# A change to a kernel

A Trainium2 kernel in Tile. Each change is traced through the code before it is run; then its result is given, and at the end why.

## The inputs

From the reference program:

~~~python
D_MODEL = 1024
BATCH = 1
SEQ = 256
DEPTH = 2
MIX_WIDTH = D_MODEL
CONV_WIDTH = MIX_WIDTH // 2
CONV_GROUPS = 4
CONV_WIN = 31
DN_WIDTH = MIX_WIDTH - CONV_WIDTH
DN_HEADS = 4
DN_HEAD_DIM = DN_WIDTH // DN_HEADS
SHORT_CONV = 4
CHUNK = 64
D_FF_DENSE = 2816
N_EXPERTS = 8
TOP_K = 2
D_FF_EXPERT = 3584
N_DENSE = (DEPTH + 1) // 2
N_MOE = DEPTH // 2
DEEPNORM_ALPHA = (2 * DEPTH) ** 0.25
DEEPNORM_BETA = (8 * DEPTH) ** -0.25
LN_EPS = 1e-5
RMS_EPS = 1e-6
L2_EPS = 1e-6
IN_SIZES = (CONV_WIDTH, CONV_WIDTH, DN_WIDTH, DN_WIDTH, DN_WIDTH, DN_WIDTH, DN_HEADS, DN_HEADS)
IN_COLS = sum(IN_SIZES)
IN_SPLITS = tuple(int(s) for s in np.cumsum(IN_SIZES)[:-1])
kernel_name = "hybrid_conformer_deltanet_deepnorm_moe"
_drawn_inputs = setup_inputs
def setup_inputs(seed: int = 0) -> dict:
    key = jax.random.key(seed)
    ks = jax.random.split(key, 24)
    f32 = jnp.float32
    nrm = lambda k, shape, scale: jax.random.normal(k, shape, f32) * scale
    dt = jnp.exp(jax.random.uniform(ks[8], (DEPTH, DN_HEADS), f32, np.log(1e-3), np.log(1e-1)))
    return {
        "x": nrm(ks[0], (BATCH, SEQ, D_MODEL), 1.0),
        "w_in": nrm(ks[1], (DEPTH, D_MODEL, IN_COLS), D_MODEL ** -0.5),
        "conv_dw_w": nrm(ks[2], (DEPTH, CONV_WIN, CONV_WIDTH), CONV_WIN ** -0.5),
        "conv_dw_b": nrm(ks[3], (DEPTH, CONV_WIDTH), 0.02),
        "conv_ln_g": 1.0 + nrm(ks[4], (DEPTH, CONV_WIDTH), 0.02),
        "conv_ln_b": nrm(ks[5], (DEPTH, CONV_WIDTH), 0.02),
        "short_conv_w": nrm(ks[6], (DEPTH, SHORT_CONV, 3 * DN_WIDTH), SHORT_CONV ** -0.5),
        "a_log": jnp.log(jax.random.uniform(ks[7], (DEPTH, DN_HEADS), f32, 1.0, 16.0)),
        "dt_bias": dt + jnp.log(-jnp.expm1(-dt)),
        "out_norm_g": 1.0 + nrm(ks[9], (DEPTH, DN_HEAD_DIM), 0.02),
        "w_out": nrm(ks[10], (DEPTH, MIX_WIDTH, D_MODEL), MIX_WIDTH ** -0.5 * DEEPNORM_BETA),
        "ln_mix_g": 1.0 + nrm(ks[11], (DEPTH, D_MODEL), 0.02),
        "ln_mix_b": nrm(ks[12], (DEPTH, D_MODEL), 0.02),
        "ffn_w_gate": nrm(ks[13], (N_DENSE, D_MODEL, D_FF_DENSE), D_MODEL ** -0.5),
        "ffn_w_up": nrm(ks[14], (N_DENSE, D_MODEL, D_FF_DENSE), D_MODEL ** -0.5),
        "ffn_w_down": nrm(ks[15], (N_DENSE, D_FF_DENSE, D_MODEL), D_FF_DENSE ** -0.5 * DEEPNORM_BETA),
        "router_w": nrm(ks[16], (N_MOE, D_MODEL, N_EXPERTS), D_MODEL ** -0.5),
        "moe_w_gate": nrm(ks[17], (N_MOE, N_EXPERTS, D_MODEL, D_FF_EXPERT), D_MODEL ** -0.5),
        "moe_w_up": nrm(ks[18], (N_MOE, N_EXPERTS, D_MODEL, D_FF_EXPERT), D_MODEL ** -0.5),
        "moe_w_down": nrm(ks[19], (N_MOE, N_EXPERTS, D_FF_EXPERT, D_MODEL), D_FF_EXPERT ** -0.5 * DEEPNORM_BETA),
        "ln_ffn_g": 1.0 + nrm(ks[20], (DEPTH, D_MODEL), 0.02),
        "ln_ffn_b": nrm(ks[21], (DEPTH, D_MODEL), 0.02),
    }
def setup_inputs(seed=0):
    import zlib
    import numpy as np
    out = dict(_drawn_inputs(seed))
    spreads = {}
    factors = {'conv_dw_b': 4.045, 'conv_ln_g': 5.105, 'conv_ln_b': 5.693, 'out_norm_g': 8.0}
    for name, (base, spread) in spreads.items():
        noise = np.random.default_rng([zlib.crc32(name.encode()), seed]).standard_normal(out[name].shape)
        drawn = base * np.exp(spread * noise) if base else spread * noise
        out[name] = __import__('jax').numpy.asarray(drawn.astype(out[name].dtype))
    for name, factor in factors.items():
        out[name] = (out[name] * factor).astype(out[name].dtype)
    return out
~~~

## The kernel

This version passes the check below. Parts that the changes do not touch are left out, as marked.

~~~python
from contextlib import ExitStack
import concourse.bass as bass
import concourse.tile as tile
from concourse import mybir
from concourse._compat import with_exitstack
F32 = mybir.dt.float32
F32R = mybir.dt.float32r
BF16 = mybir.dt.bfloat16
I32 = mybir.dt.int32
U32 = mybir.dt.uint32
AF = mybir.ActivationFunctionType
OP = mybir.AluOpType
PSUM = bass.MemoryType.PSUM
P = 128
T = 256
D = 1024
KD = 8
NH = 4
CT = 4
CW = 31
NE = 8
FF = 2816
FE = 3584
ALPHA = 4.0 ** 0.25
LEVELS = (16, 32, 64)
NPOOL = ((12, 11), (12, 11))
ORDER = (('k', 'log', 'v', 'kk', 'q', 'c0', 'inv', 'c1'), ('k', 'log', 'v', 'kk', 'inv', 'q', 'c0', 'c1'))
GROUPS = {"c0": (0, 1), "c1": (2, 3), "k": (4, 5), "q": (6, 7), "v": (8, 9)}
LO = ('NNNMMMNNMDMMNNDD', 'NMNNNNNNDDMNNNDD')
DN_FIRST = True
RAW_BUFS = 7
RAW2 = 7
HL_BUFS = 4
C_ID, C_TRIU, C_STRIU, C_IOTA, C_NEGA, C_NEGL, C_MASK = 0, 128, 256, 384, 512, 640, 768
C_B16 = C_MASK + 128 * len(LEVELS)
C_M16, C_EYE4, C_N = C_B16 + 128, C_B16 + 256, C_B16 + 384
S_DWW, S_DWB, S_LNG, S_LNB, S_SCW, S_ALOG, S_DTB = 0, 124, 128, 132, 136, 184, 188
S_N = 192
@with_exitstack
def tile_hybrid_trunk(ctx: ExitStack, tc: tile.TileContext, A: dict, out: bass.AP, stop=None):
    nc = tc.nc
    pe, act, dve, pool = nc.tensor, nc.scalar, nc.vector, nc.gpsimd
    const = ctx.enter_context(tc.tile_pool(name="const", bufs=1))
    mixers = ExitStack()
    ctx.callback(mixers.close)
    mconst = mixers.enter_context(tc.tile_pool(name="mconst", bufs=1, side="right"))
    stream = ctx.enter_context(tc.tile_pool(name="stream", bufs=2))
    acts = ctx.enter_context(tc.tile_pool(name="acts", bufs=1))
    tiny = ctx.enter_context(tc.tile_pool(name="tiny", bufs=2))
    banks = ctx.enter_context(tc.tile_pool(name="banks", bufs=1, space=PSUM))
    class Psum:
        def __init__(self, **use):
            self.use = use
        def tile(self, shape, dt, name):
            tag = self.use[name]
            return banks.tile(shape, dt, name=name, tag=tag, bufs=4 if tag == "a" else 2)
    ones = const.tile([P, P], F32, name="ones")
    dve.memset(ones, 1.0)
    hold = {}
    xT = stream.tile([P, KD, T], F32, name="xT", tag="raw", bufs=RAW_BUFS)
    for i in range(2):
        nc.sync.dma_start(xT[:, 4 * i:4 * i + 4], A["xt"][:, 4 * i:4 * i + 4])
    cst = stream.tile([P, C_N], F32, name="cst", tag="raw", bufs=RAW_BUFS)
    small = mconst.tile([P, 2, S_N], F32, name="small")
    wlog = stream.tile([P, 3, KD, NE], F32, name="wlog", tag="raw", bufs=RAW_BUFS)
    xs = acts.tile([P, 2, D], F32, name="xs")
    ong = mconst.tile([P, 2, P], F32, name="ong")
    ahead = []
    def fetch(g):
        raw = stream.tile([P, 2048], F32, name="raw", bufs=RAW_BUFS)
        nc.sync.dma_start(raw, A["win"][0, g])
        ahead.append(raw)
# ... lines 73 to 82 left out
    keep = const.tile([P, 4, P], F32, name="keep")
    dve.tensor_copy(keep, cst[:, 0:4 * P].rearrange("p (a c) -> p a c", a=4))
    ident, triu, striu, iota = [keep[:, i] for i in range(4)]
    maskb = mconst.tile([P, len(LEVELS) + 3, P], BF16, name="maskb")
# ... lines 87 to 89 left out
    ident_a = const.tile([P, P], F32, name="ident_a")
    dve.tensor_scalar(ident_a, ident, ALPHA, None, op0=OP.mult)
    identb = mconst.tile([P, P], BF16, name="identb")
    dve.tensor_copy(identb, ident)
    negm = mconst.tile([P, 2, NH, P], BF16, name="negm")
    for i, c in enumerate((C_NEGA, C_NEGL)):
        dve.tensor_copy(negm[:, i], cst[:, c:c + P][:, None, :].to_broadcast([P, NH, P]))
    xTh = acts.tile([P, KD, T], F32R, name="xTh")
    xTl = acts.tile([P, KD, T], F32R, name="xTl")
# ... lines 99 to 103 left out
    def split_small(name, src, shape):
        h = mconst.tile(shape, F32R, name=name + "h")
        l = mconst.tile(shape, F32R, name=name + "l")
        dve.tensor_copy(h, src)
        dve.tensor_tensor(l, src, h.bitcast(F32), op=OP.subtract)
        return h, l
    wlh, wll = split_small("wlog", wlog[:, 0:2], [P, 2, KD, NE])
    rwt = const.tile([P, KD, NE], F32, name="rwt")
# ... lines 112 to 115 left out
    nega = mconst.tile([P, 2, NH], F32, name="nega")
    act.activation(nega, small[:, :, S_ALOG:S_ALOG + NH], AF.Exp)
    dve.tensor_scalar(nega, nega, -2.0, None, op0=OP.mult)
    def load_w(ap):
        n = hold.get("count", 0)
        hold["count"] = n + 1
        if n < len(ahead):
            return ahead[n]
        if "extra" in hold and n % (RAW_BUFS + RAW2) >= RAW_BUFS:
            raw = hold["extra"].tile([P, 2048], F32, name="raw2", bufs=RAW2)
        else:
            raw = stream.tile([P, 2048], F32, name="raw", bufs=RAW_BUFS)
        nc.sync.dma_start(raw, ap)
        return raw
    def split_half(raw, i, eng):
        eng = pool if eng == "P" else dve
        hi = stream.tile([P, 1024], F32R, name="whi", bufs=HL_BUFS)
        low = stream.tile([P, 1024], F32R, name="wlo", bufs=HL_BUFS)
        src = raw[:, i * 1024:(i + 1) * 1024]
        act.activation(hi, src, AF.Copy)
        eng.tensor_tensor(low, src, hi.bitcast(F32), op=OP.subtract)
        return hi, low
    def halves(ap, eng):
        raw = load_w(ap)
        for i in range(2):
            if eng == "N" or (eng == "M" and i):
                yield i, raw[:, i * 1024:(i + 1) * 1024], None
            else:
                yield i, *split_half(raw, i, eng)
    def stats(parts):
        st = tiny.tile([P, 2, 6], F32, name="ln_st")
        for n, p in enumerate(parts):
            dve.bn_stats(st[:, n], p)
        mv = tiny.tile([P, 2], F32, name="ln_mv")
        dve.bn_aggr(mv, st[:, 0:len(parts)])
        v = tiny.tile([P, 1], F32, name="ln_v")
        w = tiny.tile([P, 1], F32, name="ln_w")
        y = tiny.tile([P, 1], F32, name="ln_y")
        t = tiny.tile([P, 1], F32, name="ln_t")
# ... lines 155 to 158 left out
        for _ in range(3):
# ... lines 160 to 162 left out
    def rsqrt(v, n, tag):
        y = tiny.tile([P, n], F32, name="rs_y" + tag)
        t = tiny.tile([P, n], F32, name="rs_t" + tag)
        dve.tensor_scalar(t.bitcast(I32), v.bitcast(I32), 1, None, op0=OP.logical_shift_right)
        dve.tensor_scalar(y.bitcast(I32), t.bitcast(I32), -1.0, float(0x5F3759DF), op0=OP.mult, op1=OP.add)
        for _ in range(3):
            dve.tensor_tensor(t, y, y, op=OP.mult)
            dve.scalar_tensor_tensor(t, t, -0.5, v, op0=OP.mult, op1=OP.mult)
            dve.scalar_tensor_tensor(y, t, 1.5, y, op0=OP.add, op1=OP.mult)
        return y
    def prod3(ps, ah, al, bh, bl, start, stop):
        pe.matmul(ps, ah, bh, start=start, stop=False, skip_group_check=True)
        pe.matmul(ps, ah, bl, start=False, stop=False, skip_group_check=True)
        pe.matmul(ps, al, bh, start=False, stop=stop, skip_group_check=True)
    def prodw(ps, xh, xl, xf, wh, wl, start, stop, weights_still=False):
        if wl is None:
            a, b = (wh, xf) if weights_still else (xf, wh)
            pe.matmul(ps, a, b, start=start, stop=stop, skip_group_check=True)
        elif weights_still:
            prod3(ps, wh, wl, xh, xl, start, stop)
        else:
            prod3(ps, xh, xl, wh, wl, start, stop)
    def load_gb(g, b, l, own=None):
        if own is None:
            t = stream.tile([P, 2, D], F32, name="lngb", tag="raw", bufs=RAW_BUFS)
        else:
            t = own.tile([P, 2, D], F32, name="lngb", tag="raw2", bufs=RAW2)
        for i, s in enumerate((g, b)):
            nc.sync.dma_start(t[:, i], bass.AP(tensor=s.tensor, offset=s.offset + l * D, ap=[[0, P], [1, D]]))
        return t
    def residual(tb, rs):
        for n in range(2):
            pe.matmul(rs[n], ident_a, xs[:, tb, n * 512:(n + 1) * 512], start=True, stop=False, skip_group_check=True)
    def ln_apply(tb, rs, gb):
        mean, rstd = stats(rs)
        hs = [slice(hf * 512, (hf + 1) * 512) for hf in range(2)]
        for hf in range(2):
            dve.scalar_tensor_tensor(xs[:, tb, hs[hf]], rs[hf], mean, gb[:, 0, hs[hf]], op0=OP.subtract, op1=OP.mult)
        for hf in range(2):
            dve.scalar_tensor_tensor(xs[:, tb, hs[hf]], xs[:, tb, hs[hf]], rstd, gb[:, 1, hs[hf]], op0=OP.mult, op1=OP.add)
    def ln_out(acc, gb):
        st = tiny.tile([P, 2, 2, 6], F32, name="lo_st")
        mv = tiny.tile([P, 2, 2], F32, name="lo_mv")
        v = tiny.tile([P, 2], F32, name="lo_v")
        hs = [slice(hf * 512, (hf + 1) * 512) for hf in range(2)]
        for hf in range(2):
            for tb in range(2):
                dve.bn_stats(st[:, tb, hf], acc[:, tb, hs[hf]])
        for tb in range(2):
            dve.bn_aggr(mv[:, tb], st[:, tb])
        dve.tensor_scalar(v, mv[:, :, 1], 1e-5, None, op0=OP.add)
        rstd = rsqrt(v, 2, "o")
        for tb in range(2):
            for h in hs:
                dve.scalar_tensor_tensor(acc[:, tb, h], acc[:, tb, h], mv[:, tb, 0:1], gb[:, 0, h], op0=OP.subtract, op1=OP.mult)
        for tb in range(2):
            for h in hs:
                dve.scalar_tensor_tensor(acc[:, tb, h], acc[:, tb, h], rstd[:, tb:tb + 1], gb[:, 1, h], op0=OP.mult, op1=OP.add)
                nc.sync.dma_start(out[tb][:, h], acc[:, tb, h])
    def ln_turn(tb, psum, split=True, whole=None):
        for hf in range(2):
            pt = psum.tile([P, 4, P], F32, name="tr")
            for k in range(4):
                pe.transpose(pt[:, k], xs[:, tb, (hf * 4 + k) * P:(hf * 4 + k + 1) * P], ident)
            dst = (slice(None), slice(hf * 4, hf * 4 + 4), slice(tb * P, tb * P + P))
            if not split:
                if hf:
                    dve.tensor_copy(hold["xTf"][dst], pt)
                else:
                    act.activation(hold["xTf"][dst], pt, AF.Copy)
                continue
            act.activation(xTh[dst], pt, AF.Copy)
            if whole is not None:
                act.activation(whole[dst], pt, AF.Copy)
            dve.tensor_tensor(xTl[dst], pt, xTh[dst].bitcast(F32), op=OP.subtract)
    def rowlogits(pl_, psum, wh, wl, name):
        pl = psum.tile([NE, T], F32, name="sm")
        for k in range(KD):
            prod3(pl, wh[:, k], wl[:, k], xTh[:, k], xTl[:, k], k == 0, k == KD - 1)
        ls = pl_.tile([NE, T], F32, name=name + "_ls")
        dve.tensor_copy(ls, pl)
        pt = psum.tile([P, 2, NE], F32, name="sm")
        for tb in range(2):
            pe.transpose(pt[:, tb], ls[:, tb * P:(tb + 1) * P], ident[:NE, :NE])
        lg = pl_.tile([P, 2, NE], F32, name=name + "_lg")
        dve.tensor_copy(lg, pt)
        return lg
    def mixer(l):
        with ExitStack() as late:
            mb = late.enter_context(tc.tile_pool(name="mixb", bufs=1, side="right"))
            early = ExitStack()
            ma = early.enter_context(tc.tile_pool(name="mixa", bufs=1))
            class mx:
                @staticmethod
                def tile(shape, dt, name, tag=None, bufs=1):
                    tag = tag or name
                    return (mb if tag in ("Lm", "kT", "vT", "cv", "cp") else ma).tile(shape, dt, name=name, tag=tag, bufs=bufs)
            psum = Psum(sm="a", tr="a", mm="b", ca="c")
            sm_ = small[:, l]
            NI = 2 * NH
            def bc(m, n=NI):
                return m[:, None, :].to_broadcast([P, n, P])
            def inproj(g):
                pp = psum.tile([P, 2, T], F32, name="mm")
                for hf, hi, lo in halves(A["win"][l, g], LO[l][g]):
                    for m in range(2):
                        for kk in range(4):
                            k, c = 4 * hf + kk, slice(kk * 256 + m * P, kk * 256 + (m + 1) * P)
                            prodw(pp[:, m], xTh[:, k], xTl[:, k], hold["xF"][:, k], hi[:, c], lo if lo is None else lo[:, c],
                                  k == 0 and m == 0, k == KD - 1, True)
                return pp
            hp = mx.tile([P, CT, T + CW - 1], F32, name="hp")
            dve.memset(hp[:, :, 0:CW - 1], 0.0)
            def glu(half, g):
                pg = inproj(g)
                sg = mx.tile([P, 2, T], F32, name="sg", tag="scacc", bufs=3)
                act.activation(sg, pg, AF.Tanh, scale=0.5)
                pv = inproj(g + 1)
                dve.scalar_tensor_tensor(hp[:, 2 * half:2 * half + 2, CW - 1:], sg, 1.0, pv, op0=OP.add, op1=OP.mult)
            def shortconv(g, base, dst):
                for half in range(2):
                    acc = mx.tile([P, 2, T], F32, name="scacc", bufs=3)
# ... lines 285 to 292 left out
                    th = mx.tile([P, 2, T], F32, name="th", tag="scacc", bufs=3)
                    act.activation(th, acc, AF.Tanh)
                    dve.scalar_tensor_tensor(dst[:, 2 * half:2 * half + 2], th, 1.0, acc, op0=OP.add, op1=OP.mult)
            def logit_chain():
                lg = rowlogits(mx, psum, wlh[:, l], wll[:, l], "lg")
                eb = mx.tile([P, 2, NH], F32, name="eb")
                ab = mx.tile([P, 2, NH], F32, name="ab")
                ax = mx.tile([P, 2, NH], F32, name="ax")
                ea = mx.tile([P, 2, NH], F32, name="ea")
# ... lines 302 to 305 left out
                beta = mx.tile([P, 2, NH], F32, name="beta")
                dve.tensor_scalar(beta, eb, 1.0, None, op0=OP.add)
                dve.reciprocal(beta, beta)
                z, z2, sp = [mx.tile([P, 2, NH], F32, name=n) for n in ("z", "z2", "sp")]
# ... lines 310 to 319 left out
                gg = mx.tile([P, 2, NH], F32, name="gg")
                dve.tensor_tensor(gg, sp, nega[:, l][:, None, :].to_broadcast([P, 2, NH]), op=OP.mult)
                pgc = psum.tile([P, 2, 2, NH], F32, name="sm")
                pe.matmul(pgc[:, 0], triu, gg, start=True, stop=True)
                pe.matmul(pgc[:, 1], ones, gg, start=True, stop=True)
                gc = mx.tile([P, 2, 2, NH], F32, name="gc")
                dve.tensor_copy(gc, pgc)
                ng = mx.tile([P, 2, NH], F32, name="ng")
                dve.tensor_scalar(ng, pgc[:, 0], -1.0, None, op0=OP.mult)
                return beta, gc[:, 0], ng, gc[:, 1]
            kT = mx.tile([P, NH, T], F32, name="kT")
            qT = mx.tile([P, NH, T], F32, name="qT")
            vT = mx.tile([P, NH, T], F32, name="vT")
            L = mx.tile([P, 2, NH, P], F32, name="L")
            ssk = mx.tile([P, 2, NH], F32, name="ssk")
            r2, rb, sc = [mx.tile([P, 2, NH], F32, name=n) for n in ("r2", "rb", "sc")]
            Dm = mx.tile([P, NI, P], F32, name="Dm")
            Em = mx.tile([P, NI, P], F32, name="Em")
            Lf = L.rearrange("p a h c -> p (a h) c")
            def decay(dst, tb, which, col, bias):
                pd = psum.tile([P, NH, P], F32, name="sm")
                pe.matmul(pd, identb, negm[:, which], start=True, stop=False)
                for h in range(NH):
                    pe.matmul(pd[:, h], col[:, tb, h:h + 1].to_broadcast([P, P]), ident, start=False, stop=(h == NH - 1))
                for h in range(NH):
                    act.activation(dst[:, h], pd[:, h], AF.Exp, bias=bias[:, tb, h:h + 1])
            st = {}
            def logits():
                st["log"] = logit_chain()
            def keys():
                beta, gcum, ng, _ = st["log"]
                junk = mx.tile([P, NH, P], F32, name="junk", tag="dec", bufs=2)
                pks = []
                for tb in range(2):
                    ts = slice(tb * P, (tb + 1) * P)
                    decay(L[:, tb], tb, 1, ng, gcum)
                    pk = psum.tile([P, NH, P], F32, name="sm")
# ... lines 357 to 365 left out
            def inverse():
                Lx = mx.tile([P, NI, P], F32, name="X")
                dve.tensor_tensor(Lx, Lf, bc(m16), op=OP.mult)
                Lp = mx.tile([P, 16, NI], F32, name="Lp")
                dve.tensor_reduce(Lp.rearrange("p j i -> p i j"), Lx.rearrange("p i (b j) -> p i j b", j=16),
                                  axis=mybir.AxisListType.X, op=OP.add)
                Ld = mx.tile([P, 16, NI, 4], F32, name="Ld", tag="dec", bufs=2)
                dve.tensor_copy(Ld, Lp[:, :, :, None].to_broadcast([P, 16, NI, 4]))
                W = mx.tile([P, 16, 2, 16], F32, name="W", tag="dec", bufs=2)
                dve.transpose(W.rearrange("p j b r -> p (j b r)"), Ld.rearrange("p j i x -> p (j i x)"))
                Tt = mx.tile([P, 4, 2, 16], F32, name="Tt")
                dve.tensor_copy(Tt, eye4.rearrange("p (n b r) -> p n b r", n=4, b=2))
                tm = mx.tile([P, 4, 2, 16], F32, name="tm")
# ... lines 379 to 383 left out
                Dt = mx.tile([P, 4, 32], F32, name="Dt")
                dve.transpose(Dt.rearrange("p n x -> p (n x)"), Tt.rearrange("p n b r -> p (n b r)"))
                Dp = mx.tile([P, NI, 16], F32, name="Dp")
# ... lines 387 to 389 left out
                for tb in range(2):
                    pt = psum.tile([P, NH, P], F32, name="sm")
# ... lines 392 to 394 left out
                for lev in range(3):
                    last = lev == 2
                    Lm = mx.tile([P, NI, P], F32, name="Lm", bufs=2)
                    pool.tensor_tensor(Lm, Lf, bc(mask[lev]), op=OP.mult)
                    X = mx.tile([P, NI, P], F32, name="X")
                    for tb in range(2):
                        hs = range(tb * NH, (tb + 1) * NH)
                        hsl = slice(tb * NH, (tb + 1) * NH)
                        px = psum.tile([P, NH, P], F32, name="sm")
# ... lines 404 to 406 left out
                        pe_ = psum.tile([P, NH, P], F32, name="sm")
# ... lines 408 to 410 left out
                        if not last:
                            pd = psum.tile([P, NH, P], F32, name="sm")
# ... lines 413 to 422 left out
            attnT = mx.tile([P, 2, NH, P], F32, name="attnT", tag="L")
            for tb in range(2):
                ts = slice(tb * P, (tb + 1) * P)
                decay(attnT[:, tb], tb, 0, gcum, ng)
                pk = psum.tile([P, NH, P], F32, name="sm")
# ... lines 428 to 430 left out
            peg = psum.tile([P, NH, P], F32, name="sm")
            for h in range(NH):
                pe.transpose(peg[:, h], gcum[:, 1, h:h + 1].to_broadcast([P, P]), ident)
            qg = mx.tile([P, NH, P], F32, name="qg")
            act.activation(qg, peg, AF.Exp)
            pool.tensor_tensor(qg, qT[:, :, P:], qg, op=OP.mult)
            bK = mx.tile([P, NH], F32, name="bK")
            dve.tensor_tensor(bK, ng[:, 0], glast[:, 0], op=OP.add)
            sK = mx.tile([P, NH], F32, name="sK")
            act.activation(sK, bK, AF.Exp)
            sB = mx.tile([P, NH], F32, name="sB")
            act.activation(sB, gcum[:, 1], AF.Exp)
            dve.scalar_tensor_tensor(sB, sc[:, 1], -1.0, sB, op0=OP.mult, op1=OP.mult)
            ssq = mx.tile([P, 2, NH], F32, name="ssq")
            junk2 = mx.tile([P, NH, P], F32, name="junk2", tag="dec", bufs=2)
            for tb in range(2):
                pt = psum.tile([P, NH, P], F32, name="sm")
# ... lines 448 to 451 left out
            vb = mx.tile([P, 2, NH, P], F32, name="vb")
            kd = mx.tile([P, NH, P], F32, name="kd")
            for tb in range(2):
                pt = psum.tile([P, NH, P], F32, name="sm")
# ... lines 456 to 458 left out
            pt = psum.tile([P, NH, P], F32, name="sm")
# ... lines 460 to 462 left out
            yTh, yTl = [mx.tile([P, CT, T], F32R, name=n, tag=t) for n, t in (("yTh", "kT"), ("yTl", "vT"))]
            yF = mx.tile([P, CT, T], F32, name="yF", tag="Lm", bufs=2)
            zg = mx.tile([P, 2, NH, P], F32, name="zg", tag="qT")
            def gate_out(tb, po):
                oss = mx.tile([P, NH], F32, name="oss", bufs=2)
                oq = mx.tile([P, NH, P], F32, name="oq", tag="dec", bufs=2)
# ... lines 469 to 472 left out
                o = mx.tile([P, NH, P], F32, name="o", tag="dec", bufs=2)
                pt = psum.tile([P, NH, P], F32, name="sm")
# ... lines 475 to 479 left out
            u = mx.tile([P, 2, NH, P], F32, name="u", tag="Dm")
            SX = mx.tile([P, 2, NH, P], F32, name="SX", tag="X")
            S1, X2 = SX[:, 0], SX[:, 1]
            pu = psum.tile([P, NH, P], F32, name="sm")
# ... lines 484 to 486 left out
            pS = psum.tile([P, NH, P], F32, name="sm")
# ... lines 488 to 490 left out
            px = psum.tile([P, NH, P], F32, name="sm")
# ... lines 492 to 495 left out
            pu = psum.tile([P, NH, P], F32, name="sm")
# ... lines 497 to 499 left out
            pz = [psum.tile([P, NH, P], F32, name="mm") for _ in range(2)]
# ... lines 501 to 511 left out
            po0 = psum.tile([P, NH, P], F32, name="sm")
# ... lines 513 to 515 left out
            po1 = psum.tile([P, NH, P], F32, name="sm")
# ... lines 517 to 520 left out
            cv = mx.tile([P, CT, T], F32, name="cv")
            cp = mx.tile([P, CT, T], F32, name="cp")
            for half in range(2):
                ca = psum.tile([P, 2, T], F32, name="ca")
                cs = slice(2 * half, 2 * half + 2)
                NP = NPOOL[l][half]
                for j in range(CW - NP, CW):
                    pr = cp[:, cs] if j == CW - NP else mx.tile([P, 2, T], F32, name="pr", bufs=2)
# ... lines 529 to 541 left out
            xns = mx.tile([P, 2, CT, P], F32, name="xn", tag="cp")
            for tb in range(2):
                ts = slice(tb * P, (tb + 1) * P)
                pt = psum.tile([P, CT, P], F32, name="ca")
# ... lines 546 to 550 left out
                pt = psum.tile([P, CT, P], F32, name="ca")
# ... lines 552 to 558 left out
            if l:
                hold["extra"] = ctx.enter_context(tc.tile_pool(name="pre", bufs=1))
            py = [psum.tile([P, 512], F32, name=n) for n in ("mm", "mm", "sm", "sm")]
            for tb in range(2):
                residual(tb, py[2 * tb:2 * tb + 2])
            def oproj(k, hi, lo, tb, n):
                ts, c = slice(tb * P, (tb + 1) * P), slice(n * 512, (n + 1) * 512)
                if lo is None:
                    y = (yF if k < CT else cv)[:, k % CT, ts]
                    pe.matmul(py[2 * tb + n], y, hi[:, c], start=False, stop=k == KD - 1, skip_group_check=True)
                else:
                    prod3(py[2 * tb + n], yTh[:, k % CT, ts], yTl[:, k % CT, ts], hi[:, c], lo[:, c], False, k == KD - 1)
# ... lines 571 to 580 left out
            if l:
                hold["xTf"] = acts.tile([P, KD, T], F32, name="xTf", tag="xTh")
            for tb in range(2):
                for n in range(2):
                    for k, hi, lo in tail:
                        oproj(k, hi, lo, tb, n)
                ln_apply(tb, py[2 * tb:2 * tb + 2], gb)
            for tb in range(2):
                ln_turn(tb, psum, split=l == 0)
    def ffn(l):
        with tc.tile_pool(name="ffn", bufs=2) as fx:
            psum = Psum(gu="a", tr="a", yb="b", yc="c")
            NF = FF // P
            hT = {}
            py = []
            def gateup(f):
                pp = psum.tile([P, 2, T], F32, name="gu")
                for hf, hi, lo in halves(A["fgu"][f], "D"):
                    for m in range(2):
                        for kk in range(4):
                            k, c = 4 * hf + kk, slice(kk * 256 + m * P, kk * 256 + (m + 1) * P)
                            prod3(pp[:, m], hi[:, c], lo[:, c], xTh[:, k], xTl[:, k], k == 0 and m == 0, k == KD - 1)
                sg = fx.tile([P, T], F32, name="sg")
                act.activation(sg, pp[:, 0], AF.Silu)
                dve.tensor_tensor(sg, sg, pp[:, 1], op=OP.mult)
                if f % 2 == 0:
                    hT["h"] = fx.tile([P, 2, T], F32R, name="hTh")
                    hT["l"] = fx.tile([P, 2, T], F32R, name="hTl")
                h, lo_ = hT["h"][:, f % 2], hT["l"][:, f % 2]
                act.activation(h, sg, AF.Copy)
                pool.tensor_tensor(lo_, sg, h.bitcast(F32), op=OP.subtract)
                return hT["h"], hT["l"]
            def down(kk, hi, lo, h, lo_, tb, n, last):
                ts, c = slice(tb * P, (tb + 1) * P), slice(n * 512, (n + 1) * 512)
                prod3(py[2 * tb + n], h[:, kk, ts], lo_[:, kk, ts], hi[:, c], lo[:, c], False, last)
            NG = NF // 2
            hs = []
            for g in range(NG):
                gateup(2 * g)
                hs.append(gateup(2 * g + 1))
                if g == 0:
                    py += [psum.tile([P, 512], F32, name=n) for n in ("yc", "yc", "yb", "yb")]
                    for tb in range(2):
                        residual(tb, py[2 * tb:2 * tb + 2])
                if 1 <= g < NG - 1:
                    for kk, hi, lo in halves(A["fdn"][g - 1], "D"):
                        for tb in range(2):
                            for n in range(2):
                                down(kk, hi, lo, *hs[g - 1], tb, n, False)
            tail = [(kk, hi, lo, *hs[g]) for g in (NG - 2, NG - 1) for kk, hi, lo in halves(A["fdn"][g], "D")]
            gb = load_gb(A["ln_ffn_g"], A["ln_ffn_b"], l)
            for tb in range(2):
                for n in range(2):
                    for i, t in enumerate(tail):
                        down(*t, tb, n, i == 3)
                ln_apply(tb, py[2 * tb:2 * tb + 2], gb)
            hold["xF"] = stream.tile([P, KD, T], F32, name="xF", tag="raw", bufs=RAW_BUFS)
            for tb in range(2):
                ln_turn(tb, psum, whole=hold["xF"])
    def moe(l):
        with tc.tile_pool(name="moe", bufs=1) as ex:
            psum = Psum(gu="a", y="b", sm="c")
            xTf = hold["xTf"]
            lg = psum.tile([P, 2, NE], F32, name="sm")
            pp = psum.tile([P, 3, NE], F32, name="sm")
            mx8 = ex.tile([P, 2, 8], F32, name="mx8")
            ix8 = ex.tile([P, 2, 8], U32, name="ix8")
            ixf = ex.tile([P, 2, 2], F32, name="ixf")
            sel2 = ex.tile([P, 2, 2, NE], F32, name="sel2")
            sel = ex.tile([P, 2, NE], F32, name="sel")
            posm = ex.tile([P, 2, NE], F32, name="posm")
            for tb in range(2):
                for k in range(KD):
                    pe.matmul(lg[:, tb], xTf[:, k, tb * P:(tb + 1) * P], rwt[:, k], start=(k == 0), stop=(k == KD - 1))
                dve.max(mx8[:, tb], lg[:, tb])
                dve.max_index(ix8[:, tb], mx8[:, tb], lg[:, tb])
# ... lines 657 to 660 left out
                for j in range(tb):
                    pe.matmul(pp[:, tb], ones, sel[:, j], start=(j == 0), stop=False)
                pe.matmul(pp[:, tb], striu, sel[:, tb], start=(tb == 0), stop=True)
                dve.tensor_scalar(posm[:, tb], sel[:, tb], -1e4, 1e4, op0=OP.mult, op1=OP.add)
                dve.tensor_tensor(posm[:, tb], posm[:, tb], pp[:, tb], op=OP.add)
            dv = ex.tile([P, 2], F32, name="dv")
            gt = ex.tile([P, 2, 2], F32, name="gt")
            comb = ex.tile([P, 2, NE], F32, name="comb")
            cm = ex.tile([P, 2, NE], F32, name="cm")
            cnt = ex.tile([P, 1], F32, name="cnt")
            cnti = ex.tile([P, 1], I32, name="cnti")
            def gates():
                dve.tensor_tensor(dv, mx8[:, :, 1], mx8[:, :, 0], op=OP.subtract)
                act.activation(gt[:, 1], dv, AF.Exp)
                dve.tensor_scalar(gt[:, 0], gt[:, 1], 1.0, None, op0=OP.add)
                dve.reciprocal(gt[:, 0], gt[:, 0])
                dve.tensor_tensor(gt[:, 1], gt[:, 1], gt[:, 0], op=OP.mult)
                dve.tensor_tensor(comb, sel2[:, 0], gt[:, 0][:, :, None].to_broadcast([P, 2, NE]), op=OP.mult)
                dve.tensor_tensor(cm, sel2[:, 1], gt[:, 1][:, :, None].to_broadcast([P, 2, NE]), op=OP.mult)
                dve.tensor_tensor(comb, comb, cm, op=OP.add)
                pe.matmul(pp[:, 2], ones, sel[:, 0], start=True, stop=False)
                pe.matmul(pp[:, 2], ones, sel[:, 1], start=False, stop=True)
                dve.tensor_reduce(cnt, pp[:, 2], axis=mybir.AxisListType.X, op=OP.max)
                dve.tensor_copy(cnti, cnt)
            acc = acts.tile([P, 2, D], F32, name="macc", tag="xTl")
            act.activation(acc, xs, AF.Copy, scale=ALPHA)
            def onehot(e, base):
                pm = ex.tile([P, 2, P], F32, name="pm", bufs=2)
                for tb in range(2):
                    if base:
                        dve.tensor_scalar(pm[:, tb], iota, float(base), posm[:, tb, e:e + 1], op0=OP.add, op1=OP.is_equal)
                    else:
                        dve.tensor_scalar(pm[:, tb], iota, posm[:, tb, e:e + 1], None, op0=OP.is_equal)
                return pm
            def combine(e, pm, py):
                pt = psum.tile([P, 2, P], F32, name="sm")
                for tb in range(2):
                    pe.transpose(pt[:, tb], pm[:, tb], ident)
                pmT = ex.tile([P, 2, P], F32R, name="pmT", bufs=2)
                dve.tensor_copy(pmT, pt)
                ysl = ex.tile([P, 2, D], F32R, name="ysl")
                for n in range(2):
                    ns = slice(n * 512, (n + 1) * 512)
                    act.activation(ysl[:, 0, ns], py[n], AF.Copy)
                    dve.tensor_tensor(ysl[:, 1, ns], py[n], ysl[:, 0, ns].bitcast(F32), op=OP.subtract)
                    for tb in range(2):
                        pc = psum.tile([P, 512], F32, name="sm")
                        for i in range(2):
                            pe.matmul(pc, pmT[:, tb], ysl[:, i, ns], start=(i == 0), stop=(i == 1))
                        dve.scalar_tensor_tensor(acc[:, tb, ns], pc, comb[:, tb, e:e + 1], acc[:, tb, ns], op0=OP.mult, op1=OP.add)
            def dispatch(e):
                pm = onehot(e, 0)
                if e % 2:
                    xe = acts.tile([P, 2, KD, P], F32R, name="xe", tag="xTh")
                else:
                    xe = ex.tile([P, 2, KD, P], F32R, name="xe")
                xh, xl = xe[:, 0], xe[:, 1]
                for hf in range(2):
                    pt = psum.tile([P, 4, P], F32, name="sm")
                    for tb in range(2):
                        for k in range(4):
                            pe.matmul(pt[:, k], xs[:, tb, (hf * 4 + k) * P:(hf * 4 + k + 1) * P], pm[:, tb],
                                      start=(tb == 0 and k == 0), stop=(tb == 1), skip_group_check=True)
                    s = slice(hf * 4, hf * 4 + 4)
                    act.activation(xh[:, s], pt, AF.Copy)
                    dve.tensor_tensor(xl[:, s], pt, xh[:, s].bitcast(F32), op=OP.subtract)
                return pm, xh, xl
            NJ = FE // 512
            def gateup(e, j, xh, xl, between):
                pg = psum.tile([P, 512], F32, name="gu")
                pu = psum.tile([P, 512], F32, name="gu")
                for kh in range(2):
                    if kh:
                        between()
                    for w, pp in (("mg", pg), ("mu", pu)):
                        for hf, hi, lo in halves(A[w][e, j, kh], "D"):
                            for kk in range(2):
                                k, c = kh * 4 + hf * 2 + kk, slice(kk * 512, (kk + 1) * 512)
                                prod3(pp, xh[:, k], xl[:, k], hi[:, c], lo[:, c], k == 0, k == KD - 1)
                h = ex.tile([P, 512], F32, name="h", bufs=2)
                act.activation(h, pg, AF.Silu)
                dve.tensor_tensor(h, h, pu, op=OP.mult)
                return h
            def turn(h):
                pt = psum.tile([P, 4, P], F32, name="sm")
                for k in range(4):
                    pe.transpose(pt[:, k], h[:, k * P:(k + 1) * P], ident)
                hh = ex.tile([P, 4, P], F32R, name="hh", bufs=2)
                hl = ex.tile([P, 4, P], F32R, name="hl", bufs=2)
                act.activation(hh, pt, AF.Copy)
                dve.tensor_tensor(hl, pt, hh.bitcast(F32), op=OP.subtract)
                return hh, hl
            def down(e, j, hh, hl, py):
                for kh in range(2):
                    for kk, hi, lo in halves(A["md"][e, j, kh], "D"):
                        for n in range(2):
                            k, c = kh * 2 + kk, slice(n * 512, (n + 1) * 512)
                            prod3(py[n], hh[:, k], hl[:, k], hi[:, c], lo[:, c], j == 0 and k == 0, j == NJ - 1 and k == 3)
            steps = [(e, j) for e in range(NE) for j in range(NJ)]
            disp, ys = {0: dispatch(0)}, {}
            gates()
            pend = []
            def between():
                if pend:
                    pend[2:] = turn(pend[2])
            def do_down():
                e, j, hh, hl = pend
                if j == 0:
                    ys[e] = [psum.tile([P, 512], F32, name="y") for _ in range(2)]
                down(e, j, hh, hl, ys[e])
                if j == NJ - 1:
                    combine(e, disp[e][0], ys[e])
            for e, j in steps:
                h = gateup(e, j, disp[e][1], disp[e][2], between)
                if j == NJ - 2 and e + 1 < NE:
                    disp[e + 1] = dispatch(e + 1)
                if pend:
                    do_down()
                pend[:] = e, j, h
            between()
            do_down()
# ... lines 782 to 784 left out
            with tc.If(rv > P):
                for e in range(NE):
                    pm = onehot(e, P)
                    xe = ex.tile([P, 2, KD, P], F32, name="xef", tag="xe")[:, 0]
                    for hf in range(2):
                        pt = psum.tile([P, 4, P], F32, name="sm")
                        for k in range(4):
                            for tb in range(2):
                                pe.matmul(pt[:, k], xs[:, tb, (hf * 4 + k) * P:(hf * 4 + k + 1) * P], pm[:, tb], start=(tb == 0), stop=(tb == 1))
                        act.activation(xe[:, hf * 4:hf * 4 + 4], pt, AF.Copy)
                    py = [psum.tile([P, 512], F32, name="y") for _ in range(2)]
                    for j in range(NJ):
                        pg = psum.tile([P, 512], F32, name="gu")
                        pu = psum.tile([P, 512], F32, name="gu")
                        for kh in range(2):
                            for w, pp in (("mg", pg), ("mu", pu)):
                                raw = load_w(A[w][e, j, kh])
                                for kk in range(4):
                                    k = kh * 4 + kk
                                    pe.matmul(pp, xe[:, k], raw[:, kk * 512:(kk + 1) * 512], start=(k == 0), stop=(k == KD - 1))
                        h = ex.tile([P, 512], F32, name="h", bufs=2)
                        act.activation(h, pg, AF.Silu)
                        dve.tensor_tensor(h, h, pu, op=OP.mult)
                        pt = psum.tile([P, 4, P], F32, name="sm")
                        for k in range(4):
                            pe.transpose(pt[:, k], h[:, k * P:(k + 1) * P], ident)
                        hT = ex.tile([P, 4, P], F32, name="hTf", tag="hh", bufs=2)
                        act.activation(hT, pt, AF.Copy)
                        for kh in range(2):
                            raw = load_w(A["md"][e, j, kh])
                            for kk in range(2):
                                for n in range(2):
                                    c = slice(kk * 1024 + n * 512, kk * 1024 + (n + 1) * 512)
                                    pe.matmul(py[n], hT[:, kh * 2 + kk], raw[:, c], start=(j == 0 and kh == 0 and kk == 0),
                                              stop=(j == NJ - 1 and kh == 1 and kk == 1))
                    combine(e, pm, py)
            ln_out(acc, gb)
    def dump():
        for tb in range(2):
            nc.sync.dma_start(out[tb], xs[:, tb])
# ... lines 825 to 835 left out
def layout(inputs):
# ... lines 837 to 840 left out
    A = {}
# ... lines 842 to 860 left out
        A[n] = c(g[s][0].reshape(NE, 2, 4, P, FE // 512, 512).transpose(0, 4, 1, 3, 2, 5).reshape(NE, FE // 512, 2, P, 2048))
    A["md"] = c(g["moe_w_down"][0].reshape(NE, FE // 512, 2, 2, P, D).transpose(0, 1, 2, 4, 3, 5).reshape(NE, FE // 512, 2, P, 2048))
    sm = np.zeros((P, 2, S_N), np.float32)
# ... lines 864 to 872 left out
        A[n] = c(g[n])
# ... lines 874 to 889 left out
def kernel(**inputs):
    import concourse.bacc as bacc
    from concourse.bass_utils import run_bass_kernel_spmd
    arrays = layout(inputs)
    nc = bacc.Bacc("TRN2", target_bir_lowering=False, num_devices=1)
    aps = {n: nc.dram_tensor(n, a.shape, F32, kind="ExternalInput").ap() for n, a in arrays.items()}
    out = nc.dram_tensor("out", (2, P, D), F32, kind="ExternalOutput").ap()
    with tile.TileContext(nc) as tc:
        tile_hybrid_trunk(tc, aps, out)
    r = run_bass_kernel_spmd(nc, [arrays], core_ids=[0])
    return r.results[0]["out"].reshape(1, T, D)
~~~

## The check

Each version is built for the chip and then run in the instruction-level simulator with its race detector on. The run must end, and the outputs must be finite and agree with the reference within bounds. A version can fail by a data race, a semaphore race, a deadlock, NaN or inf, wrong values, a read of memory that it has not written, or a refusal by the build. The simulator fills memory that was never written with NaN and refuses most reads of bytes that still belong to an earlier tile. Tile gives a tile its slot at its first write; tiles of one tag take their slots in the order in which the code first writes them, while other ready work may be reordered; a deadlock over slots is found when the kernel is built. The race detector takes semaphore waits and drains, with what follows from them, as order. Queue order serves between TensorE's matmuls and transposes, except in the row-tile case below; on another engine it does not order a compute instruction's write after an earlier compute instruction's read, whatever the distance. It also counts as data races, when nothing orders them, two engines on one PSUM bank and 32-partition quadrant, reads included; two matmuls from different row tiles of one tiling mode into one bank and quadrant; and two Pool instructions in which different Q7 cores both read or both write the same 16 partitions, the cores being counted from each operand's start partition. A wait on an engine's compute instruction covers its earlier compute instructions. Most reads of SBUF or PSUM bytes last written under another tensor's name are refused, padding included.

## Change 1, to the kernel above

~~~diff
--- before.py
+++ after.py
@@ -585,8 +585,9 @@
                     for k, hi, lo in tail:
                         oproj(k, hi, lo, tb, n)
                 ln_apply(tb, py[2 * tb:2 * tb + 2], gb)
-            for tb in range(2):
-                ln_turn(tb, psum, split=l == 0)
+            if not l:
+                for tb in range(2):
+                    ln_turn(tb, psum)
     def ffn(l):
         with tc.tile_pool(name="ffn", bufs=2) as fx:
             psum = Psum(gu="a", tr="a", yb="b", yc="c")
@@ -639,7 +640,7 @@
                 ln_turn(tb, psum, whole=hold["xF"])
     def moe(l):
         with tc.tile_pool(name="moe", bufs=1) as ex:
-            psum = Psum(gu="a", y="b", sm="c")
+            psum = Psum(gu="a", tr="a", y="b", sm="c")
             xTf = hold["xTf"]
             lg = psum.tile([P, 2, NE], F32, name="sm")
             pp = psum.tile([P, 3, NE], F32, name="sm")
@@ -649,7 +650,10 @@
             sel2 = ex.tile([P, 2, 2, NE], F32, name="sel2")
             sel = ex.tile([P, 2, NE], F32, name="sel")
             posm = ex.tile([P, 2, NE], F32, name="posm")
-            for tb in range(2):
+            pm0 = ex.tile([P, 2, P], F32, name="pm", bufs=2)
+            pt0 = []
+            for tb in range(2):
+                ln_turn(tb, psum, split=False)
                 for k in range(KD):
                     pe.matmul(lg[:, tb], xTf[:, k, tb * P:(tb + 1) * P], rwt[:, k], start=(k == 0), stop=(k == KD - 1))
                 dve.max(mx8[:, tb], lg[:, tb])
@@ -663,6 +667,13 @@
                 pe.matmul(pp[:, tb], striu, sel[:, tb], start=(tb == 0), stop=True)
                 dve.tensor_scalar(posm[:, tb], sel[:, tb], -1e4, 1e4, op0=OP.mult, op1=OP.add)
                 dve.tensor_tensor(posm[:, tb], posm[:, tb], pp[:, tb], op=OP.add)
+                dve.tensor_scalar(pm0[:, tb], iota, posm[:, tb, 0:1], None, op0=OP.is_equal)
+                for hf in range(2):
+                    if tb == 0:
+                        pt0.append(psum.tile([P, 4, P], F32, name="gu"))
+                    for k in range(4):
+                        pe.matmul(pt0[hf][:, k], xs[:, tb, (hf * 4 + k) * P:(hf * 4 + k + 1) * P], pm0[:, tb],
+                                  start=(tb == 0 and k == 0), stop=(tb == 1), skip_group_check=True)
             dv = ex.tile([P, 2], F32, name="dv")
             gt = ex.tile([P, 2, 2], F32, name="gt")
             comb = ex.tile([P, 2, NE], F32, name="comb")
@@ -683,17 +694,16 @@
                 dve.tensor_reduce(cnt, pp[:, 2], axis=mybir.AxisListType.X, op=OP.max)
                 dve.tensor_copy(cnti, cnt)
             acc = acts.tile([P, 2, D], F32, name="macc", tag="xTl")
-            act.activation(acc, xs, AF.Copy, scale=ALPHA)
             def onehot(e, base):
-                pm = ex.tile([P, 2, P], F32, name="pm", bufs=2)
+                pm = ex.tile([P, 2, P], F32, name="pmx", tag="ysl") if base else ex.tile([P, 2, P], F32, name="pm", bufs=2)
                 for tb in range(2):
                     if base:
                         dve.tensor_scalar(pm[:, tb], iota, float(base), posm[:, tb, e:e + 1], op0=OP.add, op1=OP.is_equal)
                     else:
                         dve.tensor_scalar(pm[:, tb], iota, posm[:, tb, e:e + 1], None, op0=OP.is_equal)
                 return pm
-            def combine(e, pm, py):
-                pt = psum.tile([P, 2, P], F32, name="sm")
+            def combine(e, pm, py, tag="sm"):
+                pt = psum.tile([P, 2, P], F32, name=tag)
                 for tb in range(2):
                     pe.transpose(pt[:, tb], pm[:, tb], ident)
                 pmT = ex.tile([P, 2, P], F32R, name="pmT", bufs=2)
@@ -704,20 +714,23 @@
                     act.activation(ysl[:, 0, ns], py[n], AF.Copy)
                     dve.tensor_tensor(ysl[:, 1, ns], py[n], ysl[:, 0, ns].bitcast(F32), op=OP.subtract)
                     for tb in range(2):
-                        pc = psum.tile([P, 512], F32, name="sm")
+                        pc = psum.tile([P, 512], F32, name=tag)
                         for i in range(2):
                             pe.matmul(pc, pmT[:, tb], ysl[:, i, ns], start=(i == 0), stop=(i == 1))
                         dve.scalar_tensor_tensor(acc[:, tb, ns], pc, comb[:, tb, e:e + 1], acc[:, tb, ns], op0=OP.mult, op1=OP.add)
+            xe0 = ex.tile([P, 4, P], F32, name="xe0", tag="hx")
             def dispatch(e):
-                pm = onehot(e, 0)
+                pm = onehot(e, 0) if e else pm0
                 if e % 2:
                     xe = acts.tile([P, 2, KD, P], F32R, name="xe", tag="xTh")
                 else:
                     xe = ex.tile([P, 2, KD, P], F32R, name="xe")
                 xh, xl = xe[:, 0], xe[:, 1]
+                if not e:
+                    act.activation(xe0, pt0[0], AF.Copy)
                 for hf in range(2):
-                    pt = psum.tile([P, 4, P], F32, name="sm")
-                    for tb in range(2):
+                    pt = psum.tile([P, 4, P], F32, name="sm") if e else pt0[hf]
+                    for tb in range(2) if e else ():
                         for k in range(4):
                             pe.matmul(pt[:, k], xs[:, tb, (hf * 4 + k) * P:(hf * 4 + k + 1) * P], pm[:, tb],
                                       start=(tb == 0 and k == 0), stop=(tb == 1), skip_group_check=True)
@@ -733,10 +746,10 @@
                     if kh:
                         between()
                     for w, pp in (("mg", pg), ("mu", pu)):
-                        for hf, hi, lo in halves(A[w][e, j, kh], "D"):
+                        for hf, hi, lo in halves(A[w][e, j, kh], "D" if e or j or kh else "N"):
                             for kk in range(2):
                                 k, c = kh * 4 + hf * 2 + kk, slice(kk * 512, (kk + 1) * 512)
-                                prod3(pp, xh[:, k], xl[:, k], hi[:, c], lo[:, c], k == 0, k == KD - 1)
+                                prodw(pp, xh[:, k], xl[:, k], xe0[:, k % 4], hi[:, c], lo if lo is None else lo[:, c], k == 0, k == KD - 1)
                 h = ex.tile([P, 512], F32, name="h", bufs=2)
                 act.activation(h, pg, AF.Silu)
                 dve.tensor_tensor(h, h, pu, op=OP.mult)
@@ -752,14 +765,14 @@
                 return hh, hl
             def down(e, j, hh, hl, py):
                 for kh in range(2):
-                    for kk, hi, lo in halves(A["md"][e, j, kh], "D"):
+                    for kk, hi, lo in ahead_md[2 * kh:2 * kh + 2] or halves(A["md"][e, j, kh], "D"):
                         for n in range(2):
                             k, c = kh * 2 + kk, slice(n * 512, (n + 1) * 512)
                             prod3(py[n], hh[:, k], hl[:, k], hi[:, c], lo[:, c], j == 0 and k == 0, j == NJ - 1 and k == 3)
             steps = [(e, j) for e in range(NE) for j in range(NJ)]
             disp, ys = {0: dispatch(0)}, {}
             gates()
-            pend = []
+            pend, ahead_md = [], []
             def between():
                 if pend:
                     pend[2:] = turn(pend[2])
@@ -772,13 +785,15 @@
                     combine(e, disp[e][0], ys[e])
             for e, j in steps:
                 h = gateup(e, j, disp[e][1], disp[e][2], between)
+                if not (e or j):
+                    act.activation(acc, xs, AF.Copy, scale=ALPHA)
                 if j == NJ - 2 and e + 1 < NE:
                     disp[e + 1] = dispatch(e + 1)
                 if pend:
                     do_down()
                 pend[:] = e, j, h
-            between()
-            do_down()
+            for kh in range(2):
+                ahead_md += halves(A["md"][NE - 1, NJ - 1, kh], "D")
             gb = load_gb(A["ln_ffn_g"], A["ln_ffn_b"], l, hold["extra"])
             del hold["extra"]
             rv = nc.values_load(cnti[0:1, 0:1], min_val=0, max_val=T)
@@ -787,12 +802,12 @@
                     pm = onehot(e, P)
                     xe = ex.tile([P, 2, KD, P], F32, name="xef", tag="xe")[:, 0]
                     for hf in range(2):
-                        pt = psum.tile([P, 4, P], F32, name="sm")
+                        pt = psum.tile([P, 4, P], F32, name="gu")
                         for k in range(4):
                             for tb in range(2):
                                 pe.matmul(pt[:, k], xs[:, tb, (hf * 4 + k) * P:(hf * 4 + k + 1) * P], pm[:, tb], start=(tb == 0), stop=(tb == 1))
                         act.activation(xe[:, hf * 4:hf * 4 + 4], pt, AF.Copy)
-                    py = [psum.tile([P, 512], F32, name="y") for _ in range(2)]
+                    py = [psum.tile([P, 512], F32, name="sm") for _ in range(2)]
                     for j in range(NJ):
                         pg = psum.tile([P, 512], F32, name="gu")
                         pu = psum.tile([P, 512], F32, name="gu")
@@ -802,10 +817,10 @@
                                 for kk in range(4):
                                     k = kh * 4 + kk
                                     pe.matmul(pp, xe[:, k], raw[:, kk * 512:(kk + 1) * 512], start=(k == 0), stop=(k == KD - 1))
-                        h = ex.tile([P, 512], F32, name="h", bufs=2)
+                        h = ex.tile([P, 512], F32, name="hx")
                         act.activation(h, pg, AF.Silu)
                         dve.tensor_tensor(h, h, pu, op=OP.mult)
-                        pt = psum.tile([P, 4, P], F32, name="sm")
+                        pt = psum.tile([P, 4, P], F32, name="gu")
                         for k in range(4):
                             pe.transpose(pt[:, k], h[:, k * P:(k + 1) * P], ident)
                         hT = ex.tile([P, 4, P], F32, name="hTf", tag="hh", bufs=2)
@@ -817,7 +832,9 @@
                                     c = slice(kk * 1024 + n * 512, kk * 1024 + (n + 1) * 512)
                                     pe.matmul(py[n], hT[:, kh * 2 + kk], raw[:, c], start=(j == 0 and kh == 0 and kk == 0),
                                               stop=(j == NJ - 1 and kh == 1 and kk == 1))
-                    combine(e, pm, py)
+                    combine(e, pm, py, "gu")
+            between()
+            do_down()
             ln_out(acc, gb)
     def dump():
         for tb in range(2):
~~~

### Trace

1. The hunks in order.
- H1: the mixer's closing `ln_turn` runs only for `l == 0`.
- H2: the moe `Psum` gains `tr="a"`.
- H3: new `pm0` (tag `pm`, 2 slots) and list `pt0`; `ln_turn(tb, psum, split=False)` moves into the routing loop and writes `xTf` through tag `a`.
- H4: expert 0's one-hot and gather matmuls move into that loop, into two `gu` tiles (tag `a`).
- H5: the write of `acc` leaves; `onehot` with `base` uses `pmx`, `tag="ysl"`; `combine` takes a PSUM name.
- H6: `pc` follows that name; new `xe0` (tag `hx`, 1 slot); `dispatch(0)` reads `pt0`.
- H7: step (0,0), `kh == 0`, uses unsplit weights through `prodw`.
- H8: `down` may take `ahead_md`.
- H9: `acc` is written after the first `gateup`; the last `between(); do_down()` leave; the last down weights are split before the `If`.
- H10 to H12: inside the `If`, `pt` moves to `gu`, `py` to `sm` (tag `c`), `h` to `hx`, `combine` gets `"gu"`; `between(); do_down()` follow the `If`.

2. H1, H3: who writes `xTf` before the router reads it? The mixer only declares it (`tag="xTh"`). At tb=0 `ln_turn` writes `[:, 0:4, 0:128]` on ScalarE and `[:, 4:8, 0:128]` on VectorE. The router matmul then reads `xTf[:, k, 0:128]` for k=0..7. At tb=1 the same happens for columns 128:256. Each read is covered.

3. H3, H4: slots of tag `a`, which has 4. tb=0: two `tr` tiles, each released after its copy, then `pt0[0]` and `pt0[1]`, held until `dispatch(0)`. tb=1: two more `tr` tiles use the other two slots. The mixer's `py[2]`, `py[3]` (tag `a`) end at `ln_apply(1)`, which needs nothing from moe. Peak four of four.

4. H4: written-bits. `pt0[hf]` is 4×128×4 = 2048 bytes, one bank. `start` is set at tb=0, k=0 only. The Trainium skill, "PSUM — Partial Sum Buffer", states that a first matmul clears the bits of its whole bank, and that later matmuls overwrite where a bit is clear and add where it is set. So k=1..3 of tb=0 overwrite and tb=1 adds. The starts of `tr`, `lg` and `pp` fall in other live tiles, hence other banks. `posm[:, 0]` depends on `pp[:, 0]` alone, complete before `pm0[:, 0]` is written.

5. H6, H7: `xe0` holds `pt0[0]`, that is k=0..3. The `"N"` mode applies only at e=0, j=0, kh=0, where k = hf*2+kk runs 0..3, so `xe0[:, k % 4]` is the right block. Both operands are F32, the output 512 columns. At kh=1 `prod3` adds with `start=False` onto set bits, and it takes `xh`, `xl` as before. ScalarE and VectorE both read `pt0[0]`; Tile serialises two engines on one tile's bank.

6. H9: `acc` is first written after `gateup(0,0)` from `xs`, which moe never writes. Its first reader is `combine(0)`, at step (1,0). The write stands earlier in the code.

7. H8, H9: `ahead_md`. It is empty through the loop, so the slice is falsy and `halves` runs. After the loop `pend` is (7,6). Four halves are split: four `whi` and four `wlo` tiles, with `HL_BUFS = 4`. All slots are held across the `If`. The body uses `load_w` only, never `split_half`, so it asks for none. The raws of those halves are released after the split. Index 2*kh+kk matches `kk` yielded by `halves`.

8. Tiles live across the `If`, against what the body requests.
- `ys[7]`: both slots of tag `b`; the body no longer uses `y`.
- `h` of (7,6), tag `h`: the body uses `hx`, whose `xe0` ended at step (0,0).
- `disp[7][0]`, tag `pm`: the body uses `pmx`.
- `hh`, `xe`, `pmT`, tag `c`: earlier tiles end before the `If`.
- `gb` holds one `raw2` slot; `del hold["extra"]` sends the body's loads to `raw`.
None of these blocks the body.

9. Tag `a` in the body. Per j: `pg`, `pu`, then `pt`, three of four. `combine(..., "gu")` takes `pt` and four `pc` in turn, each released by its reader. `py` fills tag `c`, and nothing else in the body names `sm`. That closes.

10. H5: does `pmx` collide with `ysl`? The pool is `tc.tile_pool(name="moe", bufs=1)`. `ex.tile([P, 2, P], F32, name="pmx", tag="ysl")` and `ex.tile([P, 2, D], F32R, name="ysl")` give no `bufs`, and the default tag is the name. One slot serves both. Body, e=0:
- `onehot(0, P)` writes `pmx`, which takes the slot, free since `combine(6)`.
- The gather matmuls read it.
- Its last readers are in `combine`: `pe.transpose(pt[:, tb], pm[:, tb], ident)`.
- The first write of `ysl` is `act.activation(ysl[:, 0, ns], py[n], AF.Copy)`, later in the code.
The suspicion: do the transposes need anything that waits for `ysl`? They need a tag `a` slot. Its earlier holders are `pg`, `pu`, `pt` of j=6, released by Silu, the multiply and the `hT` copy, none of which touches `ysl`. So `pmx` is released, then `ysl` takes the slot.

11. Next trips. At e=1 the new `pmx` waits for `ysl` of e=0, whose last readers are the `pc` matmuls. Those need `pmT`, `ysl` and a tag `a` slot. Could e=1's tiles fill tag `a` first? Tiles of one tag are first written in code order, so the four `pc` come before e=1's `pt`. The chain `pmx`, `ysl`, `pmx` has no cycle through e=7. After the `If`, `combine(7)` takes `ysl` once the body's last one ends. Every byte read from `pmx` was written under that name.

12. After the `If`. `between()` turns `h` of (7,6) through tag `c`. `do_down()` runs with j=6: `start` is false, and it adds onto `ys[7]`. The body starts groups only in tags `a` and `c`, so the bits of tag `b` remain set on either branch. `combine(7)` updates `acc`, then `ln_out` reads it. The sum into `acc` only changes order. `gates()` and its read of `pp` end before the body needs tag `c`.

13. Space. The only new tag is `hx`, 2048 bytes per partition; `pmx` (1 KiB) fits the 8 KiB `ysl` slot. The total cannot be formed from the printed lines. The reuse of tags hints at tightness, and the Trainium skill does not say how much this kernel leaves. Lines between `max_index` and the `pp` matmuls, and the mixer's tail, are left out and are not guessed.

14. Weighing. No traced read lacks a writer, no slot chain closes a cycle, and the accumulation flags hold. The riskiest new access is the accumulation into `ys[7]` after the `If`, with `whi`/`wlo` at four of four; it is closed by `py = [psum.tile([P, 512], F32, name="sm") ...]` and by the body's use of `load_w` alone. Next is the single `ysl` slot, closed by the transposes preceding the `ysl` write. The remaining risk is 2 KiB more SBUF. The version is expected to pass.

Verdict before the run: it passes the check (chance of passing: 72 in 100).

### Result

The version passed the check.

## Why change 1 passed

A near version deadlocked:

~~~text
DeadlockException: Deadlock detected!
Tile pm_13328 (needed by I-13327, BassTileConditionalBlock from kernel.py::800) is waiting for a slot of tag 'pm' (without tag= or offset=, a tile's tag is its name) of pool 'moe' (bufs=2); only 1 of that tag's slots is held (by pm_12024), but this control-flow block can't start until as many are free as its body uses.
If the tiles on a line above must be live at the same time, raise bufs= for their tag or give some of them another tag.
  line 914, in kernel: with tile.TileContext(nc) as tc:
~~~

From that version to this one:

~~~diff
--- before.py
+++ after.py
@@ -696,5 +696,5 @@
             acc = acts.tile([P, 2, D], F32, name="macc", tag="xTl")
             def onehot(e, base):
-                pm = ex.tile([P, 2, P], F32, name="pm", bufs=2)
+                pm = ex.tile([P, 2, P], F32, name="pmx", tag="ysl") if base else ex.tile([P, 2, P], F32, name="pm", bufs=2)
                 for tb in range(2):
                     if base:
@@ -719,5 +719,5 @@
                             pe.matmul(pc, pmT[:, tb], ysl[:, i, ns], start=(i == 0), stop=(i == 1))
                         dve.scalar_tensor_tensor(acc[:, tb, ns], pc, comb[:, tb, e:e + 1], acc[:, tb, ns], op0=OP.mult, op1=OP.add)
-            xe0 = ex.tile([P, 4, P], F32, name="xe0", tag="h", bufs=2)
+            xe0 = ex.tile([P, 4, P], F32, name="xe0", tag="hx")
             def dispatch(e):
                 pm = onehot(e, 0) if e else pm0
@@ -818,5 +818,5 @@
                                     k = kh * 4 + kk
                                     pe.matmul(pp, xe[:, k], raw[:, kk * 512:(kk + 1) * 512], start=(k == 0), stop=(k == KD - 1))
-                        h = ex.tile([P, 512], F32, name="hx", tag="h", bufs=2)
+                        h = ex.tile([P, 512], F32, name="hx")
                         act.activation(h, pg, AF.Silu)
                         dve.tensor_tensor(h, h, pu, op=OP.mult)
~~~

The risk lies in moving the last `between()` and `do_down()` after `with tc.If(rv > P):`. Expert 7's tiles now stay live across the block: its `pm`, read by `combine` afterwards, `h` of step (7,6), `ys[7]` and four `whi`/`wlo` pairs.

The deciding rule comes from the message: a conditional block cannot start until as many slots of a tag are free as its body uses. One held slot can therefore block it.

In the near version the body's `onehot(e, P)` still took tag `pm` (`bufs=2`) for its eight tiles. One slot was held by `pm_12024`, likely expert 7's `pm`, which is released only after the block. So I-13327 waited for ever with `pm_13328`. The line that prevents this is `ex.tile([P, 2, P], F32, name="pmx", tag="ysl") if base`: the last `ysl` before the block ends in `combine` of expert 6.

The near version's `name="hx", tag="h", bufs=2` has the same shape against the pending `h`. It would likely block as well; not run alone. This version gives `hx` its own tag, whose `xe0` ends at step (0,0).

The original kernel used `pm` and `h` inside the block safely, because `between()` and `do_down()` ran before it and released both.

The trace in hindsight. The forecast was right. Step 8 decided it: it paired tiles live across the `If` with what the body uses in their place, `pm` against `pmx` and `h` against `hx`. It did not state the rule that the block needs its slots free at entry, and step 14 ranked `ys[7]` and `ysl` above the `pm` slot, where the near version failed.

Step 4 is false in "`posm[:, 0]` depends on `pp[:, 0]` alone": it is first computed from `sel[:, 0]`. No printed line writes `sel`, so that step rested partly on left-out lines.

The result settles step 13's doubt: the 2048 bytes of `hx` fit. It settles nothing about the chip.

To carry over. When a change moves a tile's last reader from before a `tc.If` to after it, list the tags still held at the block's entry and check that as many slots of each are free as the body uses; one free slot of two was not enough here.
